# A change to a kernel

A Trainium2 kernel in raw Bass. Each change is traced through the code before it is run; then its result is given, and at the end why.

## The inputs

From the reference program:

~~~python
D_MODEL = 1024
BATCH = 1
SEQ = 1024
DEPTH = 2
GRID_W = 64
Q_BLOCK = 128
HEAD_DIM = 64
EPS = 1e-6
ROPE_THETA = 10000.0
A_HEADS = 8
A_KV_HEADS = 2
A_GROUPS = A_HEADS // A_KV_HEADS
A_Q = A_HEADS * HEAD_DIM
A_KV = A_KV_HEADS * HEAD_DIM
A_OUT = A_Q
B_HEADS = 8
B_NOPE = 64
B_ROPE = 32
B_V = 64
B_Q_LORA = 256
B_KV_LORA = 128
B_OUT = B_HEADS * B_V
C_HEADS = 16
C_KV_HEADS = 4
C_GROUPS = C_HEADS // C_KV_HEADS
C_Q = C_HEADS * HEAD_DIM
C_KV = C_KV_HEADS * HEAD_DIM
WINDOW = 128
EVEN_IN = A_Q + 2 * A_KV + A_OUT + B_Q_LORA + B_KV_LORA + B_ROPE + B_OUT
EVEN_MIX = A_OUT + B_OUT
ODD_IN = C_Q + 2 * C_KV + C_Q
ODD_MIX = C_Q
N_EVEN = (DEPTH + 1) // 2
N_ODD = DEPTH // 2
DEPTH_2 = 1
CHUNK = 64
D_MIX = D_MODEL
D_LRU = D_MIX // 2
LRU_BLOCKS = 8
LRU_BLOCK = D_LRU // LRU_BLOCKS
CONV_WIDTH = 4
LRU_C = 8.0
GLA_HEADS = 4
GLA_DV = (D_MIX - D_LRU) // GLA_HEADS
GLA_DK = GLA_DV // 2
GLA_K = GLA_HEADS * GLA_DK
GLA_V = GLA_HEADS * GLA_DV
GATE_RANK = 16
GATE_TAU = 16.0
def setup_inputs(seed=0):
    out = dict(first_inputs(seed))
    for name, value in second_inputs(seed + 1).items():
        if name != "x":
            out[name + "_2"] = value
    return out
def setup_inputs(seed=0):
    import zlib
    import numpy as np
    out = dict(_drawn_inputs(seed))
    spreads = {}
    factors = {'norm_w': 8.0,
     'a_q_norm': 8.0,
     'a_k_norm': 8.0,
     'b_q_lora_norm': 8.0,
     'b_kv_lora_norm': 8.0,
     'c_sink': 8.0,
     'norm1_2': 2.899,
     'lru_ba_2': 36.326,
     'lru_bi_2': 32.542,
     'gla_b_alpha_2': 8.0,
     'gla_norm_2': 6.818,
     'norm2_2': 4.29,
     'final_norm_2': 7.767,
     'conv_b_2': 3.217}
    for name, (base, spread) in spreads.items():
        noise = np.random.default_rng([zlib.crc32(name.encode()), seed]).standard_normal(out[name].shape)
        drawn = base * np.exp(spread * noise) if base else spread * noise
        out[name] = __import__('jax').numpy.asarray(drawn.astype(out[name].dtype))
    for name, factor in factors.items():
        out[name] = (out[name] * factor).astype(out[name].dtype)
    return out
~~~

## The kernel

This version passes the check below. Parts that the changes do not touch are left out, as marked.

~~~python
from contextlib import ExitStack
import numpy as np
import concourse.bass as bass
from concourse import mybir
F32 = mybir.dt.float32
F32R = mybir.dt.float32r
ALU = mybir.AluOpType
ACT = mybir.ActivationFunctionType
AX_X = mybir.AxisListType.X
P = 128
SEQ = 1024
DM = 1024
# ... lines 13 to 47 left out
    at = angles(tok, B_ROPE)
# ... lines 49 to 56 left out
    at, where = 0, {}
# ... lines 58 to 61 left out
class Signal:
    def __init__(self, sem, known):
        self.sem, self.known, self.n, self.values = sem, known, 0, {}
    def up(self, *key, by=1):
        self.n += by
        self.values[key] = self.n
        return self.sem, by
    def landed(self, *key):
        return self.up(*key, by=16)
    def at(self, *key):
        return self.sem, (1 if self.known is None else self.known[key])
    def all_so_far(self):
        return self.sem, self.n
    def steps(self, *names):
        return [Step(self, name) for name in names]
# ... lines 77 to 79 left out
    def up(self, *key):
        return self.chain.up(self.name, *key)
    def at(self, *key):
        return self.chain.at(self.name, *key)
# ... lines 84 to 87 left out
def build(nc, d, where, known):
# ... lines 89 to 91 left out
    def signal(name):
        signals[name] = Signal(ctx.enter_context(nc.semaphore(name)), known[name] if known else None)
        return signals[name]
# ... lines 95 to 132 left out
    class Stage:
        def __init__(self, x, squares, high, low):
            self.x, self.sq, self.high, self.low = x, squares, high, low
# ... lines 136 to 175 left out
    def pool_low(t):
        raw, high, low = places(t)
        pool.wait_ge(*w_high.at(t))
        pool.tensor_tensor(low[:, :, :], raw[:, :, :], high[:, :, :].bitcast(F32), ALU.subtract).then_inc(*w_low.up(t))
    def pe_feature(t, k, high, low):
# ... lines 181 to 187 left out
        terms = ((both, high), (both, low)) if w.stacked else ((wh, high), (wh, low), (wl, high))
# ... lines 189 to 194 left out
    def pe_tile(t, high, low, made=None, beside=None):
        for k in range(tiles[t].kt):
            if made:
                pe.wait_ge(*made(k))
            pe_feature(t, k, high, low)
            if beside:
                beside(k)
    def pe_two_tiles(first, second, high, low, made):
        for k in range(DT - 2):
            pe.wait_ge(*made(k))
            pe_feature(first, k, high, low)
            pe_feature(second, k, high, low)
        for t in (first, second):
            for k in range(DT - 2, DT):
                pe.wait_ge(*made(k))
                pe_feature(t, k, high, low)
# ... lines 211 to 232 left out
    B_PARTS = [("n", 0), ("k", 0), ("r", 0), ("r", 1), ("n", 1), ("k", 1), ("n", 2), ("k", 2), ("n", 3), ("k", 3)]
# ... lines 234 to 293 left out
    def dve_spread(n, rc, at=FIRST, spot=None):
# ... lines 295 to 299 left out
    def pe_spread(n, at=FIRST, spot=None, bank=6):
# ... lines 301 to 307 left out
    def dve_normalize(n, gain, shift, turned=None, at=FIRST, plain=None):
        dve.wait_ge(*spread_turned.at(turned or n))
        for f in range(DT + 1):
# ... lines 311 to 317 left out
            if f:
                p = f - 1
                dve.wait_ge(*n_high.at(n, p))
                dve.scalar_tensor_tensor(at.low[:, p, :], T1[:, p % 2, :], shift[:, p:p + 1] if shift is not None else 0.0,
# ... lines 322 to 500 left out
    def dve_start():
# ... lines 502 to 525 left out
        dve.tensor_tensor(MOD[:, 0:16], ps[:, 4, 0:16], col["ada_b"][:, 0:16], ALU.add).then_inc(*mod_made.up(0, "sum", "first"))
        dve.wait_ge(*mod_made.at(0, "sum", "first"))
# ... lines 528 to 565 left out
    CQH, CQL = place("CQH", 35, [P, 2, SEQ], F32R), place("CQL", 15, [P, 2, SEQ], F32R)
    CKH, CKL = place("CKH", 23, [P, 1, SEQ], F32R), place("CKL", 27, [P, 1, SEQ], F32R)
    KRR = place("KRR", 31, [P, SEQ])
    tables_in = signal("tables_in")
    rope_mm, rope_turned = signal("rope_pe").steps("mm", "turned")
    rope_swapped = [signal("rope_swapped0"), signal("rope_swapped1")]
    rope_copied, rope_sr = signal("rope_act").steps("copied", "sr")
    rope_ms, rope_rc, rope_spread, rope_parts, rope_added, rope_done = signal("rope_dve").steps(
        "ms", "rc", "spread", "parts", "added", "done")
    va_turned, va_copied, krs_high, krs_low = signal("va_turned"), signal("va_copied"), signal("krs_high"), signal("krs_low")
    lat_summed, lat_turned = signal("lat_pe").steps("summed", "turned")
    lat_copied, lat_sr, lat_high = signal("lat_act").steps("copied", "sr", "high")
    lat_ms, lat_rc, lat_spread, lat_scaled, lat_low = signal("lat_dve").steps("ms", "rc", "spread", "scaled", "low")
# ... lines 579 to 830 left out
    mixed, ri_wide, v_high, v_low, pool_gated, pool_q_high, *pool_lows = pool_made.steps(
        "mixed", "ri_wide", "v_high", "v_low", "gated", "q_high", "q_low", "k_low", "r_low")
    first_lows = signal("first_low").steps("q_low", "k_low", "r_low")
# ... lines 834 to 1147 left out
    def pe_b_proj():
        pe.wait_ge(*e_done.at("A", N - 1))
        pe.wait_ge(*uv_low.at())
        for i, t in enumerate(B_PROJ):
            high, low = (CKH, CKL) if B_PARTS[i][0] == "k" else (CQH, CQL)
            pe_tile(t, high, low)
# ... lines 1154 to 1213 left out
        def beside(s):
            if s == 18:
                pool_in_turn()
                pool_low(EVEN_OUT[0])
                pool.wait_ge(*w_low.at(EVEN_OUT[0]))
        pool_dense(B, beside)
    def sp_even_out():
        sp.wait_ge(*rope_added.at("B1"))
        sp_weights(EVEN_OUT[0])
        sp.wait_ge(*mixed.at("B", N // 2 - 1))
        sp_weights(EVEN_OUT[1])
        sp.dma_start(X[:, :, :], d["spill"]).then_inc(*x_back.landed(0))
        for t in EVEN_OUT[2:]:
            sp_weights(t)
    def pe_even_out():
        pe.wait_ge(*e_done.at("B", N - 1))
        pe_stay_awake(14, 2 * (EVEN_OUT[0] % 2))
        for f, t in enumerate(EVEN_OUT):
            pe_tile(t, HH, HL, made=(lambda k: m_low.at(0, k)) if f == 0 else None)
        pe_stay_awake(8, 4)
        pe_token_sums(1, 4)
        pe_stay_awake(5, 5)
        pe_spread(1)
        pe_stay_awake(13, 0)
    def act_even_out():
        act.wait_ge(*mixed.at("B", N // 2 - 1))
        act_split_mix(0, lambda f: MIX[:, f, :])
        act_out_tiles(EVEN_OUT, 1)
        act_root(1)
    def pool_even_out():
        pool_in_turn()
        for t in EVEN_OUT[1:]:
            pool_low(t)
    def dve_even_out():
        dve.wait_ge(*mixed.at("B", N // 2 - 1))
        dve_split_mix(0, lambda f: MIX[:, f, :])
        dve_no_squares(1)
        dve.wait_ge(*x_back.at(0))
        for f, t in enumerate(EVEN_OUT[:-1]):
            dve_residual(t, f, MOD[:, 16:24])
            dve_add_square(1, f)
        dve_last_residual(EVEN_OUT[-1], MOD[:, 16:24])
        for h in range(2):
            dve_add_last_square(1, h)
        dve.wait_ge(*tok_summed.at(1))
        dve_inverse_root(1, ps[:, 4, 0:TT], RC)
        dve_spread(1, RC)
    QC, KC = place("QC", 3, [P, DT, SEQ]), place("KC", 35, [P, 2, SEQ])
    VC, VFC = place("VC", 43, [P, TT, C_KV * HD]), place("VFC", 51, [P, 2, SEQ])
    vc_turned, vc_copied = signal("vc_turned"), signal("vc_copied")
    soft = signal("soft")
    GATE67 = place("GATE67", 103.5, [P, 26, SEQ])
    def mix_of(f):
        return GATE67[:, 25 * (f - 6), :] if f >= 6 else MIX[:, f, :]
    def mix_pair(i, n):
        return GATE67[:, 0:26:25, rows(n)] if i == C_KV - 1 else MIX[:, 2 * i:2 * i + 2, rows(n)]
    NB, ORING, K1, K2, T_1, T_2 = 8, 4, slice(0, DT // 2), slice(DT // 2, DT), halves(0), halves(1)
    ONE, TWO, THREE, FOUR, FIVE, SIX, SEVEN = range(1, 8)
    O_ORDER = [(THREE, FIVE, TWO, SIX, FOUR, SEVEN, ONE)] * (NB - 1) + [(SEVEN, ONE, THREE, FIVE, TWO, SIX, FOUR)]
    O_STEPS = [(j, o) for j in range(NB) for o in O_ORDER[j]]
    O_SUMS = {FIVE: ((0, 0), (0, 1), ALU.add), TWO: ((1, 0), (1, 1), ALU.add), ONE: ((0, 0), (1, 1), ALU.add),
              SEVEN: ((0, 1), (1, 1), ALU.subtract), SIX: ((1, 0), (0, 0), ALU.subtract)}
    O_PLAIN = {THREE: (0, 0), FOUR: (1, 1)}
    O_SHARES = {ONE: ((0, 0, 1), (1, 1, 1)), TWO: ((1, 0, 1), (1, 1, -1)), THREE: ((0, 1, 1), (1, 1, 1)),
                FOUR: ((0, 0, 1), (1, 0, 1)), FIVE: ((0, 1, 1), (0, 0, -1)), SIX: ((1, 1, 1),), SEVEN: ((0, 0, 1),)}
    EARLY, LATE = ODD_KV[2] % 2, ODD_KV[3] % 2
    O_RAW = place("O_RAW", 79.5, [P, DT, SEQ])
    O_HIGH = place("O_HIGH", 79.5, [P, DT, SEQ], F32R)
    O_S3, O_S3R = place("O_S3", 59, [P, 2, DT // 2, HALF], F32R), place("O_S3R", 67, [P, DT // 2, HALF])
    O_W = [[place("O_W00", 111.5, [P, DT, P]), place("O_W01", 115.5, [P, DT, P])],
           [place("O_W10", 127.5 + 4 * LATE, [P, DT, P]), place("O_W11", 135.5 + 4 * LATE, [P, DT, P])]]
    O_SLOT = (119.5, 123.5, 127.5 + 4 * EARLY, 135.5 + 4 * EARLY)
    O_WH = [place(f"O_WH{i}", kb, [P, DT // 2, P], F32R) for i, kb in enumerate(O_SLOT)]
    O_WL = [place(f"O_WL{i}", kb + 2, [P, DT // 2, P], F32R) for i, kb in enumerate(O_SLOT)]
    O_WS = [place(f"O_WS{i}", kb + 2, [P, DT // 2, P]) for i, kb in enumerate(O_SLOT)]
    GST = place("GST", 51, [P, 2, SEQ])
    O_RSUM = {THREE: O_S3R[:, :, :], SIX: O_RAW[:, K1, T_2], FOUR: O_RAW[:, K2, T_1], ONE: O_RAW[:, K2, T_2], SEVEN: O_RAW[:, K1, T_1]}
    O_X = {THREE: (O_S3[:, 0], O_S3[:, 1]), FIVE: (HH[:, K2, T_2], HL[:, K2, T_2]), TWO: (HH[:, K1, T_1], HL[:, K1, T_1]),
           SIX: (HH[:, K1, T_2], HL[:, K1, T_2]), FOUR: (HH[:, K2, T_1], HL[:, K2, T_1]),
           SEVEN: (O_HIGH[:, K1, T_2], O_HIGH[:, K1, T_1]), ONE: (O_HIGH[:, K2, T_1], O_HIGH[:, K2, T_2])}
# ... lines 1294 to 1302 stand in the diff
        return len(O_ORDER[j]) * (j + 1) - 1
    def od_sharers(j, g, n):
        return [o for o in O_ORDER[j] if any(share[:2] == (g, n) for share in O_SHARES[o])]
    def od_moved(j, o, g, n):
        return (od_copied if od_sharers(j, g, n)[0] == o else od_added).at(j, o, g, n)
    def od_whole(j, g, n):
        return od_moved(j, od_sharers(j, g, n)[-1], g, n)
    def od_out(j, g, n):
        return GST[:, g, halves(n)] if j < C_KV else QC[:, 2 * (j - C_KV) + g, halves(n)]
    def od_block(j, g, c):
        return O_W[j % 2][g][:, (K1, K2)[c], :]
    def sp_odd_pair(j):
        if j >= 2:
            sp.wait_ge(*od_wlow.at(od_end(j - 2)))
        elif j == 1:
            sp.wait_ge(*w_used.at(ODD_KV[3]))
        else:
            sp.wait_ge(*n_low.at(1, DT - 1))
            sp.wait_ge(*od_raw.at(DT - 1))
        c0 = O_G + 2 * P * j if j < C_KV else O_Q + 2 * P * (j - C_KV)
        for g in range(2):
            for dst, src in cols(odd_in, c0 + g * P)(O_W[j % 2][g][:, :, :]):
                sp.dma_start(dst, src).then_inc(*ow_in[j % 2].landed(j, g))
    def sp_gates_out(j):
        for g in range(2):
            sp.wait_ge(*gate_made.at(j, g))
            sp.dma_start(d["gates"][:, 2 * j + g, :], GST[:, g, :]).then_inc(*gates_out[g].landed(j))
    def sp_gates_in():
        for f in range(8):
            if f == 0:
                sp.wait_ge(*od_used.at(od_step(NB - 1, SEVEN)))
                for g in range(2):
                    sp.wait_ge(*gates_out[g].at(C_KV - 1))
            elif f == 4:
                sp.wait_ge(*od_used.at(od_step(NB - 1, ONE)))
            elif f == 7:
                sp.wait_ge(*od_used.at(od_end(NB - 1)))
            sp.dma_start(mix_of(f), d["gates"][:, f, :]).then_inc(*gates_in[f // 2].landed(f))
    def sp_odd_proj():
        for t in ODD_KV[:3]:
            sp_weights(t)
        sp.wait_ge(*ev_dve.at(EVEN_OUT[-1]))
        sp.dma_start(d["spill"], X[:, :, :]).then_inc(*x_spilled.landed(1))
        sp_weights(ODD_KV[3])
        sp.dma_start(AWAY[:, :], const("away")).then_inc(*c_tables.landed(0))
        sp.dma_start(SLOPE[:, :], const("slopes")).then_inc(*c_tables.landed(1))
        sp.dma_start(SINK[:, :], d["c_sink"][0:1, :].to_broadcast([P, C_HEADS])).then_inc(*c_tables.landed(2))
        for j in range(NB):
            sp_odd_pair(j)
            if 2 <= j < 2 + C_KV:
                sp_gates_out(j - 2)
        sp_gates_in()
    def pe_odd_free(q):
        j, o = O_STEPS[q]
        for g, n, _ in O_SHARES[o]:
            pe.wait_ge(*od_moved(j, o, g, n))
    def pe_odd_product(q):
        j, o = O_STEPS[q]
        bank = q % 8
        pe.wait_ge(*od_wlow.at(q))
        if q >= 8:
            pe_odd_free(q - 8)
        elif bank < 4:
            pe.wait_ge(*evicted(ODD_KV[2 + (bank // 2 != EARLY)]))
        else:
            pe.wait_ge(*vc_copied.at(bank // 2 - 2))
        high, low = O_X[o]
        for k in range(DT // 2):
            if j == 0 and o in O_RSUM and k % 2 == 0:
                pe.wait_ge(*od_low.at(o, k // 2))
            for m, (w, x) in enumerate(((O_WH, high), (O_WH, low), (O_WL, high))):
                last = pe.matmul(ps[:, bank, :], w[q % ORING][:, k, :], x[:, k, :], start=(k == 0 and m == 0),
                                 stop=(k == DT // 2 - 1 and m == 2))
        last.then_inc(*od_used.up(q))
    def pe_odd_proj():
        pe_two_tiles(ODD_KV[0], ODD_KV[1], HH, HL, lambda k: n_low.at(1, k))
        pe_tile(ODD_KV[2], HH, HL)
        pe_tile(ODD_KV[3], HH, HL)
        for q in range(len(O_STEPS)):
            pe_odd_product(q)
            if q < 2:
                pe.wait_ge(*ev_act.at(ODD_KV[2 + q]))
                for t in range(TT):
                    last = pe.transpose(pair(4 + 2 * q)[:, rows(t)], VFC[:, q, rows(t)], IDENT[:, :])
                last.then_inc(*vc_turned.up(q))
    def act_odd_high(o):
        for i in range(2):
            act.wait_ge(*od_sum.at(o, i))
            if o == THREE:
                act.wait_ge(*w_used.at(ODD_KV[0]))
            elif o in (SIX, FOUR):
                act.wait_ge(*w_used.at(ODD_KV[3]))
            else:
                act.wait_ge(*od_low.at(SIX if o == SEVEN else FOUR, i))
            c = slice(2 * i, 2 * i + 2)
            act.activation(O_X[o][0][:, c, :], O_RSUM[o][:, c, :], ACT.Copy).then_inc(*od_high.up(o, i))
# ... lines 1399 to 1405 stand in the diff
            if q >= ORING:
                act.wait_ge(*od_used.at(q - ORING))
            else:
                act.wait_ge(*w_used.at(ODD_KV[2]))
                act.wait_ge(*w_low.at(ODD_KV[3]))
            src = od_block(j, *O_PLAIN[o])
        act.activation(O_WH[q % ORING][:, :, :], src, ACT.Copy).then_inc(*od_whigh.up(q))
    def act_odd_copies(q):
        j, o = O_STEPS[q]
        act.wait_ge(*od_used.at(q))
        for g, n, sign in O_SHARES[o]:
            if od_sharers(j, g, n)[0] == o:
                if j == 0:
                    act.wait_ge(*vc_turned.at(1))
                elif j < C_KV:
                    act.wait_ge(*gates_out[g].at(j - 1))
                else:
                    act.wait_ge(*x_spilled.at(1))
                act.activation(od_out(j, g, n), ps[:, q % 8, :], ACT.Copy, scale=float(sign)).then_inc(*od_copied.up(j, o, g, n))
    def act_odd_gates(j):
        for g in range(2):
            for n in range(2):
                act.wait_ge(*od_whole(j, g, n))
            act.activation(GST[:, g, :], GST[:, g, :], ACT.Silu).then_inc(*gate_made.up(j, g))
    def act_odd_proj():
        act_two_tiles(ODD_KV[0])
        def plain(f):
            act.activation(O_RAW[:, f, :], T1[:, f % 2, :], ACT.Identity, bias=MOD[:, 24 + f:25 + f]).then_inc(*od_raw.up(f))
        act_normalize(1, MOD[:, 24:32], plain=plain)
        act_high(ODD_KV[2])
        act.activation(SP8[:, 0, :], col["lambda"], ACT.Abs).then_inc(*soft.up("abs"))
        act.wait_ge(*soft.at("abs"))
        act.activation(SP8[:, 1, :], SP8[:, 0, :], ACT.Exp, scale=-1.0).then_inc(*soft.up("exp"))
        for i in range(2):
            act_evict(ODD_KV[i], KC[:, i, :], scale=HD ** -0.5)
        act_high(ODD_KV[3])
        act_odd_high(THREE)
        for q in range(ORING - 1):
            act_odd_weight(q)
        for i in range(2):
            act_evict(ODD_KV[2 + i], VFC[:, i, :])
        act_odd_high(SIX)
        act_odd_high(FOUR)
        act_odd_weight(ORING - 1)
        act_odd_high(SEVEN)
        act_odd_high(ONE)
        for q, (j, o) in enumerate(O_STEPS):
            s = q % len(O_ORDER[0])
            if ORING <= q + ORING - 1 < len(O_STEPS):
                act_odd_weight(q + ORING - 1)
            if s == 0 and 1 <= j <= C_KV:
                act_odd_gates(j - 1)
            if s < 2 and j < C_KV:
                continue
            for p in range(3 if s == 2 and j < C_KV else 1):
                act_odd_copies(q - (2 - p if s == 2 and j < C_KV else 0))
            if j == NB - 1 and s == 3:
                act_c_keys(0)
            elif j == NB - 1 and s in (4, 5):
# ... lines 1465 to 1471 stand in the diff
        if q >= ORING:
            pool.wait_ge(*od_used.at(q - ORING))
        else:
            pool.wait_ge(*w_used.at(ODD_KV[2]))
            pool.wait_ge(*w_low.at(ODD_KV[3]))
        pool.tensor_tensor(O_WS[q % ORING][:, :, :], od_block(j, *a), od_block(j, *b), op).then_inc(*od_wsum.up(q))
    def pool_odd_low(q):
        j, o = O_STEPS[q]
        pool.wait_ge(*od_whigh.at(q))
        src = O_WS[q % ORING][:, :, :] if o in O_SUMS else od_block(j, *O_PLAIN[o])
        pool.tensor_tensor(O_WL[q % ORING][:, :, :], src, O_WH[q % ORING][:, :, :].bitcast(F32),
                           ALU.subtract).then_inc(*od_wlow.up(q))
    def pool_odd_proj():
        for t in ODD_KV:
            pool_low(t)
        pool_odd_sum(0)
        for q in range(len(O_STEPS)):
            if q + 1 < len(O_STEPS):
                pool_odd_sum(q + 1)
            pool_odd_low(q)
        pool.wait_ge(*od_wlow.at(od_end(NB - 1)))
        pool.wait_ge(*c_tables.at(2))
        for hd in range(4):
            pool_c_bias(0, hd)
            pool.wait_ge(*c_bias.at(0, hd))
    def dve_odd_sum(o):
        for i in range(2):
            c, e = slice(2 * i, 2 * i + 2), slice(DT // 2 + 2 * i, DT // 2 + 2 * i + 2)
            r11, r12, r21, r22 = O_RAW[:, c, T_1], O_RAW[:, c, T_2], O_RAW[:, e, T_1], O_RAW[:, e, T_2]
            if o == THREE:
                dve.wait_ge(*od_raw.at(DT // 2 + 2 * i + 1))
                dve.wait_ge(*w_used.at(ODD_KV[0]))
                a, b, op = r12, r22, ALU.subtract
            elif o == SIX:
                dve.wait_ge(*od_sum.at(THREE, i))
                a, b, op = r11, r12, ALU.add
            elif o == FOUR:
                a, b, op = r21, r11, ALU.subtract
            elif o == ONE:
                dve.wait_ge(*od_sum.at(THREE, i))
                a, b, op = r11, r22, ALU.add
            else:
                for before in (SIX, FOUR, ONE):
                    dve.wait_ge(*od_sum.at(before, i))
                a, b, op = r21, r22, ALU.add
            dve.tensor_tensor(O_RSUM[o][:, c, :], a, b, op).then_inc(*od_sum.up(o, i))
    def dve_odd_low(o):
        for i in range(2):
            c = slice(2 * i, 2 * i + 2)
            dve.wait_ge(*od_high.at(o, i))
            dve.tensor_tensor(O_X[o][1][:, c, :], O_RSUM[o][:, c, :], O_X[o][0][:, c, :].bitcast(F32),
                              ALU.subtract).then_inc(*od_low.up(o, i))
    def dve_odd_adds(q):
        j, o = O_STEPS[q]
        for g, n, sign in O_SHARES[o]:
            sharers = od_sharers(j, g, n)
            i = sharers.index(o)
            if i:
                dve.wait_ge(*od_used.at(q))
                for share in O_SHARES[o]:
                    if od_sharers(j, *share[:2])[0] == o:
                        dve.wait_ge(*od_copied.at(j, o, *share[:2]))
# ... lines 1534 to 1539 stand in the diff
        dve.tensor_scalar(SP8[:, 2, :], SP8[:, 1, :], 2.0, None, ALU.add).then_inc(*soft.up("two"))
        dve.wait_ge(*soft.at("two"))
        dve.reciprocal(SP8[:, 3, :], SP8[:, 2, :]).then_inc(*soft.up("over"))
        dve.wait_ge(*soft.at("over"))
        dve.tensor_tensor(SP8[:, 4, :], SP8[:, 1, :], SP8[:, 3, :], ALU.mult).then_inc(*soft.up("z"))
        dve.wait_ge(*soft.at("z"))
        dve.tensor_tensor(SP8[:, 5, :], SP8[:, 4, :], SP8[:, 4, :], ALU.mult).then_inc(*soft.up("zz"))
        dve.memset(SP8[:, 6, :], 1.0 / (2 * terms + 1)).then_inc(*soft.up("sum", terms))
        dve.wait_ge(*soft.at("zz"))
        for k in range(terms - 1, -1, -1):
            dve.wait_ge(*soft.at("sum", k + 1))
            dve.tensor_tensor(SP8[:, 6, :], SP8[:, 6, :], SP8[:, 5, :], ALU.mult).then_inc(*soft.up("times", k))
            dve.wait_ge(*soft.at("times", k))
            dve.tensor_scalar(SP8[:, 6, :], SP8[:, 6, :], 1.0 / (2 * k + 1), None, ALU.add).then_inc(*soft.up("sum", k))
        dve.wait_ge(*soft.at("sum", 0))
        dve.tensor_tensor(SP8[:, 6, :], SP8[:, 6, :], SP8[:, 4, :], ALU.mult).then_inc(*soft.up("atanh"))
        dve.tensor_scalar(SP8[:, 7, :], lam, -1.0, 0.0, ALU.mult, ALU.max).then_inc(*soft.up("max"))
        dve.wait_ge(*soft.at("max"))
        dve.scalar_tensor_tensor(SP8[:, 7, :], SP8[:, 6, :], 2.0, SP8[:, 7, :], ALU.mult, ALU.add).then_inc(*soft.up("plus"))
        dve.wait_ge(*soft.at("plus"))
        for j, f in enumerate((-LRU_C, -2 * LRU_C, LRU_C)):
            dve.tensor_scalar(NSP[:, j, :], SP8[:, 7, :], f, None, ALU.mult).then_inc(*soft.up("scaled", j))
    def dve_odd_proj():
        dve_normalize(1, GS[:, 1, :], MOD[:, 24:32], plain=od_raw)
        for o in (THREE, SIX, FOUR, ONE, SEVEN):
            dve_odd_sum(o)
            if o == SIX:
                dve_odd_low(THREE)
        dve_odd_low(SIX)
        dve_odd_low(FOUR)
        for f in range(2):
            dve.wait_ge(*vc_turned.at(f))
# ... lines 1572 to 1578 stand in the diff
        dve.wait_ge(*c_tables.at(2))
        dve.tensor_scalar(NSINK[:, :], SINK[:, :], -1.0, None, ALU.mult).then_inc(*c_sinks.up())
        for r in range(2):
            dve.wait_ge(*c_key_high.at(0, r))
            dve.tensor_tensor(C_KL[0][rows(r, HD), :], KC[0:HD, 0, :], C_KH[0:HD, 0, :].bitcast(F32),
                              ALU.subtract).then_inc(*c_key_low0.up(0, r))
        for t in range(2):
            dve.wait_ge(*c_query_high.at(t))
            dve.tensor_tensor(C_QL[:, t, :], QC[:, t, :], C_QH[t][:, :].bitcast(F32), ALU.subtract).then_inc(
                *c_query_low0.up(t))
    NG = C_KV * TT
    NU = 2 * NG
    C_KH, C_QL = place("C_KH", 59, [P, C_KV, SEQ], F32R), place("C_QL", 3, [P, DT, SEQ], F32R)
    C_KL = [place(f"C_KL{i}", kb, [P, SEQ], F32R) for i, kb in enumerate((107.5, 149.75, 153.75, 157.75))]
    C_QH = [place(f"C_QH{i}", kb, [P, SEQ], F32R) for i, kb in enumerate((51, 55, 161.75, 165.75))]
    C_VS = place("C_VS", 169.75, [P, 2, TT, P], F32R)
    C_PTH, C_PTL = place("C_PTH", 177.75, [P, 2, 3, 4, P], F32R), place("C_PTL", 189.75, [P, 2, 3, 4, P], F32R)
    C_SB, C_PR = place("C_SB", 143.5, [P, 4, WIN + 1]), place("C_PR", 133.5, [P, 4, WIN + 1])
    C_OT, C_O2 = place("C_OT", 139.53125, [P, HALF]), [place("C_O20", 141.53125, [P, 2 * P]), place("C_O21", 117.75, [P, 2 * P])]
    AWAY, C_RID, C_G = place("AWAY", 75, [P, WIN]), place("C_RID", 76.5, [P, 2 * P]), place("C_G", 77.5, [P, 2, 2 * P])
    BF = [place("BF0", 111.5, [P, 4, WIN]), place("BF1", 127.5, [P, 4, WIN])]
    C_RS, C_RI, C_NM = (place(n, 117.5 + 0.03125 * i, [P, 2, 4]) for i, n in enumerate(("C_RS", "C_RI", "C_NM")))
    c_tables = signal("c_tables")
    c_scored, c_turned, c_spread, c_summed = signal("c_scored"), signal("c_turned"), signal("c_spread"), signal("c_summed")
    c_biased, c_low, c_inverse, c_gated, c_added, c_key_low0, c_query_low0, c_sinks = signal("c_dve").steps(
        "biased", "low", "inverse", "gated", "added", "key_low0", "query_low0", "sinks")
    c_raised, c_high, c_moved, c_key_high, c_query_high, c_sink = signal("c_act").steps(
        "raised", "high", "moved", "key_high", "query_high", "sink")
    c_pool = signal("c_pool")
    c_mixed, c_wide, c_bias, c_v_high, c_values, c_key_low, c_query_low = c_pool.steps(
        "mixed", "wide", "bias", "v_high", "values", "key_low", "query_low")
    def window(n):
        lo, hi = max(n - 1, 0), min(n + 2, TT)
        return lo, hi, (P if n == 0 else 0)
    def key_low_of(i):
        return (c_key_low if i else c_key_low0).at(i, 1)
    def query_low_of(t):
        return (c_query_low if t >= 2 else c_query_low0).at(t)
    def c_pool_in_turn():
        pool.wait_ge(*c_pool.all_so_far())
    def pe_c_scores(u):
        g, p = u // 2, u % 2
        i, n = g // TT, g % TT
        lo, hi, _ = window(n)
        w, t, keys = (hi - lo) * P, 2 * i + p, slice(lo * P, hi * P)
        if n == 0:
            if p == 0:
                pe.wait_ge(*key_low_of(i))
            pe.wait_ge(*query_low_of(t))
        high, low = C_QH[t % 4], C_QL[:, t, :]
        for m, (q, k) in enumerate(((high, C_KH[:, i, :]), (low, C_KH[:, i, :]), (high, C_KL[i]))):
            for j in range(2):
                if u and m == 0:
                    pe.wait_ge(*c_biased.at(u - 1, j))
                r = rows(j, HD)
                last = pe.matmul(ps[:, j, 0:w], q[r, rows(n)], k[r, keys], start=(m == 0), stop=(m == 2))
                if m == 2:
                    last.then_inc(*c_scored.up(u, j))
    def pe_c_turn(u):
        p = u % 2
        lo, hi, _ = window(u // 2 % TT)
        nk = hi - lo
        pe.wait_ge(*c_raised.at(u, 1))
        if u >= 2:
            pe.wait_ge(*c_low.at(u - 2))
        for j in range(2):
            for k in range(nk):
                last = pe.transpose(ps[:, 2 + 2 * p + j, rows(k)], C_PR[:, 2 * p + j, rows(3 - nk + k)], IDENT[:, :])
        last.then_inc(*c_turned.up(u))
    def pe_c_spread(g):
        pe.wait_ge(*c_wide.at(g))
        if g:
            pe.wait_ge(*c_gated.at(g - 1))
        for t in range(2):
            last = pe.transpose(ps[:, 7, rows(t)], C_RID[:, rows(t)], IDENT[:, :])
        last.then_inc(*c_spread.up(g))
    def pe_c_values(g):
        i, n = g // TT, g % TT
        lo, hi, _ = window(n)
        pe.wait_ge(*c_low.at(2 * g + 1))
# ... lines 1659 to 1667 left out
    def pe_attention_c():
        last = len(O_STEPS)
# ... lines 1670 to 1706 left out
    def dve_c_low(u):
        low, turned = of_pair(u, C_PTL)
        high, _ = of_pair(u, C_PTH)
        dve.wait_ge(*c_high.at(u))
        dve.tensor_tensor(low, turned, high.bitcast(F32), ALU.subtract).then_inc(*c_low.up(u))
# ... lines 1712 to 1726 left out
    def dve_c_add(g):
# ... lines 1728 to 1730 left out
        for e in range(2):
            high, low = (x.rearrange("p (t e n) -> p e t n", t=2, e=2)[:, e]
                         for x in (ps[0:HD, 6, :], C_OT[0:HD, :]))
            last = dve.tensor_tensor(C_O2[g % 2][rows(e, HD), :].rearrange("p (t n) -> p t n", t=2), high, low, ALU.add)
# ... lines 1735 to 1749 left out
    def act_c_keys(i):
        base = (i % 2) * HD
        if i == 0:
            act.wait_ge(*od_used.at(od_step(NB - 1, THREE)))
# ... lines 1754 to 1787 left out
    def act_attention_c():
        act.wait_ge(*od_used.at(od_end(NB - 1)))
# ... lines 1790 to 1849 left out
    def pool_attention_c():
        pool.wait_ge(*od_used.at(od_end(NB - 1)))
# ... lines 1852 to 1956 left out
    lru_r, lru_i, lru_e, lru_th, lru_rt = signal("lru_act").steps("r", "i", "e", "th", "rt")
    lru_conv, lru_ix, lru_sq, lru_x, lru_h = signal("lru_dve").steps("conv", "ix", "sq", "x", "h")
    gla_mm, kd_turned, v_turned, state_mm = signal("gla_pe").steps("mm", "kd_turned", "v_turned", "state_mm")
    gla_z, gla_abs, gla_exp, gla_ln, gla_dec, gla_decay, v_copied = signal("gla_act").steps(
        "z", "abs", "exp", "ln", "dec", "decay", "v_copied")
    gla_lg, gla_bc, gla_left, gla_kd, kd_copied, state = signal("gla_dve").steps(
        "lg", "bc", "left", "kd", "kd_copied", "state")
    o_mm, o_sums, o_turned = signal("o_pe").steps("mm", "sums", "turned")
    o_sq, o_sr = signal("o_act").steps("sq", "sr")
    o_moved, o_ms, o_rc, o_spread, o_done, gate_mixed = signal("o_dve").steps("moved", "ms", "rc", "spread", "done", "mixed")
# ... lines 1967 to 2328 left out
        act_out_tiles(S_OUT, 3, more, at=LAST)
# ... lines 2330 to 2345 left out
        dve_last_residual(t, at=LAST)
# ... lines 2347 to 2662 left out
    def dve_add(j, name, after, dst, a, b, op=ALU.add, copied=None, waits=()):
# ... lines 2664 to 2751 left out
    x_gained, out_act = signal("end_act").steps("gained", "out")
# ... lines 2753 to 2893 left out
~~~

## The check

Each version is built for the chip and then run in the instruction-level simulator with its race detector on. The run must end, and the outputs must be finite and agree with the reference within bounds. A version can fail by a data race, a semaphore race, a deadlock, NaN or inf, wrong values, a read of memory that it has not written, or a refusal by the build. The simulator fills memory that was never written with NaN and refuses most reads of bytes that still belong to an earlier tile.

## Change 1, to the kernel above

~~~diff
--- before.py
+++ after.py
@@ -1294,9 +1294,11 @@
     ow_in, od_used = [signal("od_w_in0"), signal("od_w_in1")], signal("od_used")
     od_wsum, od_wlow = signal("od_pool").steps("wsum", "wlow")
     od_raw, od_high, od_whigh, od_copied, gate_made = signal("od_act").steps("raw", "high", "whigh", "copied", "gate")
-    od_sum, od_low, od_added = signal("od_dve").steps("sum", "low", "added")
+    od_sum, od_low, od_added, od_wsum_dve = signal("od_dve").steps("sum", "low", "added", "wsum")
     gates_out = [signal("gates_out0"), signal("gates_out1")]
     gates_in = [signal(f"gates_in{i}") for i in range(C_KV)]
+    def od_sum_on_dve(q):
+        return q >= ORING and O_STEPS[q][1] in (SIX, SEVEN, TWO)
     def od_step(j, o):
         return O_STEPS.index((j, o))
     def od_end(j):
@@ -1399,7 +1401,7 @@
     def act_odd_weight(q):
         j, o = O_STEPS[q]
         if o in O_SUMS:
-            act.wait_ge(*od_wsum.at(q))
+            act.wait_ge(*(od_wsum_dve if od_sum_on_dve(q) else od_wsum).at(q))
             src = O_WS[q % ORING][:, :, :]
         else:
             act.wait_ge(*ow_in[j % 2].at(j, 1))
@@ -1465,7 +1467,7 @@
                 act_c_query(s - 4)
     def pool_odd_sum(q):
         j, o = O_STEPS[q]
-        if o not in O_SUMS:
+        if o not in O_SUMS or od_sum_on_dve(q):
             return
         a, b, op = O_SUMS[o]
         pool.wait_ge(*ow_in[j % 2].at(j, 1))
@@ -1534,6 +1536,13 @@
                 dve.wait_ge(*od_moved(j, sharers[i - 1], g, n))
                 dve.tensor_tensor(od_out(j, g, n), od_out(j, g, n), ps[:, q % 8, :],
                                   ALU.add if sign > 0 else ALU.subtract).then_inc(*od_added.up(j, o, g, n))
+    def dve_odd_weight(q):
+        if q < len(O_STEPS) and od_sum_on_dve(q):
+            j, o = O_STEPS[q]
+            a, b, op = O_SUMS[o]
+            dve.wait_ge(*ow_in[j % 2].at(j, 1))
+            dve.wait_ge(*od_used.at(q - ORING))
+            dve.tensor_tensor(O_WS[q % ORING][:, :, :], od_block(j, *a), od_block(j, *b), op).then_inc(*od_wsum_dve.up(q))
     def dve_softplus():
         lam, terms = col["lambda"], 9
         dve.wait_ge(*soft.at("exp"))
@@ -1572,7 +1581,10 @@
             dve.tensor_copy(VC[:, :, rows(f)], pair(4 + 2 * f).rearrange("p (t n) -> p t n", t=TT)).then_inc(*vc_copied.up(f))
         dve_odd_low(SEVEN)
         dve_odd_low(ONE)
+        dve_odd_weight(ORING)
         for q, (j, o) in enumerate(O_STEPS):
+            if q > 1:
+                dve_odd_weight(q + ORING - 1)
             dve_odd_adds(q)
             if q == od_end(1):
                 dve_softplus()
~~~

### Trace

1. The diff, hunk by hunk.
 - Signals: `od_dve` gains a fourth step, `od_wsum_dve`. `od_sum_on_dve(q)` is true for q >= 4 with o in SIX, SEVEN, TWO.
 - `act_odd_weight`: the wait ahead of reading `O_WS[q % 4]` picks `od_wsum_dve` or `od_wsum`.
 - `pool_odd_sum`: returns early for those q.
 - `dve_odd_weight(q)`: new. It reads two `O_W[j % 2]` blocks, writes `O_WS[q % 4]`, and increments `od_dve`.
 - `dve_odd_proj`: calls `dve_odd_weight(ORING)` before the loop, and `dve_odd_weight(q + 3)` before `dve_odd_adds(q)` for q > 1.

2. Numbering of steps. For j = 0 the order gives q0 THREE, q1 FIVE, q2 TWO, q3 SIX, q4 FOUR, q5 SEVEN, q6 ONE. For j = 1: q7 THREE, q8 FIVE, q9 TWO, q10 SIX, q11 FOUR, q12 SEVEN, q13 ONE. For j = 7: q49 SEVEN, q50 ONE, q51 THREE, q52 FIVE, q53 TWO, q54 SIX, q55 FOUR. The DVE therefore takes q5, 9, 10, 12, 16, and so on to 49, 53, 54.

3. Is every moved sum issued exactly once? `dve_odd_weight(4)` meets FOUR and does nothing. Loop trips q = 2, 3, ... ask for 5, 6, ... and trip 52 asks for 55. Trips 53 to 55 ask for 56 to 58, cut by `q < len(O_STEPS)`. Sums for q1, q2 and q3 (FIVE, TWO, SIX below ORING) stay on Pool. Each moved q is covered once, and Pool skips it by the same predicate.

4. Is the slot free when the DVE writes it? For q5 the slot is 1, last used by q1. The readers of `O_WS[1]` are the ACT copy giving `od_whigh` 1 and Pool's `pool_odd_low(1)` giving `od_wlow` 1. PE's product 1 begins with `pe.wait_ge(*od_wlow.at(q))`, and Pool's low 1 waited on `od_whigh.at(q)`. So `dve.wait_ge(*od_used.at(q - ORING))` covers both readers, and the write-after-read is ordered.

5. Do readers see the new sum? ACT waits on `od_wsum_dve`. Pool's low pass reads `O_WS` after `pool.wait_ge(*od_whigh.at(q))`, and that increment comes from the ACT instruction which itself waited on the sum. Ordered transitively.

6. Are the weight blocks still in place? The DVE waits `ow_in[j % 2].at(j, 1)`. The refill in `sp_odd_pair(j)` waits `od_wlow.at(od_end(j - 2))`, and Pool's lows follow every sum of that pair through `od_whigh`. The refill stays behind the DVE read.

7. Operand legality. Both inputs and the output are SBUF fp32 views over all 128 partitions starting at partition 0, so both inputs share a start quadrant. No PSUM operand is involved, and no new storage is placed.

8. Can the new producer on the DVE be reached? This is a queue question: ACT's read of the sum now depends on how far the DVE has come, and the DVE's adds depend on ACT's copies. ScalarE and VectorE queues are strict FIFO by the Trainium skill's PSUM page, so a blocked wait holds everything behind it.

9. ACT's order for j = 0. Trip q0: `ORING <= q + ORING - 1` is 4 <= 3, false; s = 0 and j < C_KV, so `continue`. Trip q1: `act_odd_weight(4)` is FOUR, a plain block, waiting on `od_used.at(0)`; then `continue`, with no copies. Trip q2: `act_odd_weight(5)` comes first, then `for p in range(3 ...)` runs `act_odd_copies` for q = 0, 1, 2. C_KV is 4 here, so both branches apply for j = 0.
 `act_odd_weight(5)`: o is SEVEN, which is in `O_SUMS`, and `od_sum_on_dve(5)` is true. ACT waits on `od_wsum_dve.at(5)` before any copy of q0 or q1.

10. The DVE's order for j = 0. `dve_odd_weight(4)` is empty. Trip q0, THREE: shares (0,1) and (1,1). The sharers of (0,1) are THREE, FIVE; those of (1,1) are THREE, TWO, SIX, ONE. THREE is index 0 in both, so `if i:` skips both.
 Trip q1, FIVE: `q > 1` is false, so no weight call. Shares are (0,1) and (0,0). For (0,1), i = 1. The DVE waits `od_used.at(1)`. The inner loop then finds FIVE first among the sharers of (0,0), which are FIVE, FOUR, SEVEN, ONE, so the DVE waits `od_copied.at(0, FIVE, 0, 0)`. After it comes `od_moved(0, THREE, 0, 1)`, which is `od_copied.at(0, THREE, 0, 1)`.
 Only trip q2 issues `dve_odd_weight(5)`.

11. Who supplies `od_copied.at(0, FIVE, 0, 0)`? Only `act_odd_copies(1)`, which ACT issues in trip q2 at p = 1, behind `act_odd_weight(5)`. That one waits for `od_wsum_dve` 5, which the DVE issues behind `dve_odd_adds(1)`. The cycle closes: ACT weight 5 -> DVE weight 5 -> DVE adds 1 -> ACT copies 1 -> ACT weight 5.

12. Could another increment open it? `od_wsum_dve.at(5)` is a value of the `od_dve` chain, counted after the `added` increment of FIVE's (0,1). The DVE is blocked before that increment, so the count is at least two short. Likewise `od_act` cannot reach the value for FIVE's copy, since `od_whigh` 5 and the copies come later on ACT. Pool no longer supplies sum 5, and its low 5 waits on `od_whigh` 5. PE's product 5 waits on `od_wlow` 5. No third engine helps.

13. Is this timing dependent? No: both waits sit in fixed program order. Step 9's delay of copies to s = 2 meets SEVEN at q + 3. Elsewhere: trip s = 6 (q6) asks ACT for weight 9 (TWO), needing DVE adds through q5, whose copies ACT made in trip q2; that one would pass. For j = 7 copies are made each trip, so trip 50 asking for 53 needs adds through 49, already copied.

14. Weighing. Slot reuse, visibility, weight lifetime, coverage and legality close at steps 3 to 7. The cycle of step 11 is certain on every schedule and arises at the first moved sum, q = 5, before any value produced by it could be wrong. The forecast is a hang in the odd projection, with ACT and the DVE each waiting on the other.

Verdict before the run: it deadlocks (chance of passing: 3 in 100).

### Result

The version deadlocked.

~~~text
DeadlockException: Deadlock detected!
simulate(): machine quiescent with 8 timeline(s) still parked — deadlock:
  Core 0: ACT waits for DVE, DVE waits for ACT.
  Core 0: ACT is stuck at I-16338 (Activation, kernel.py:1414): od_dve (Sem192) is 20 and must be >= 22. DVE I-20352 (TensorTensor, kernel.py:1537) would add 1, but comes 1 instruction after I-20351, where DVE is stuck; 85 more instructions would add to it.
  Core 0: DVE is stuck at I-20351 (EventSemaphore, just before kernel.py:1537): od_act (Sem191) is 23 and must be >= 27. ACT I-16338 (Activation, kernel.py:1414) would add 1, but ACT is stuck at it; 90 more instructions would add to it.
  Core 0: PE is stuck at I-6541 (EventSemaphore, just before kernel.py:1376): od_pool (Sem190) is 9 and must be >= 10. PL I-24020 (TensorTensor, kernel.py:1484) would add 1, but PL is stuck at it; 64 more instructions would add to it.
  Core 0: SP is stuck at I-559 (DMACopy, kernel.py:1327): od_pool (Sem190) is 9 and must be >= 11. PL I-24020 (TensorTensor, kernel.py:1484) would add 1, but PL is stuck at it; 64 more instructions would add to it.
  Core 0: PL is stuck at I-24020 (TensorTensor, kernel.py:1484): od_act (Sem191) is 23 and must be >= 24. ACT I-16338 (Activation, kernel.py:1414) would add 1, but ACT is stuck at it; 90 more instructions would add to it.
~~~

## Trying a fix

Step 11 found this cycle: `od_dve` 20 needs 22, the add and then sum 5, while `od_act` 23 needs 27 for FIVE's copy. The call `dve_odd_weight(q + ORING - 1)` set it off; the sum must precede `dve_odd_adds(1)`, and its counterparts in j = 1 to 3 likewise.

~~~diff
--- before.py
+++ after.py
@@ -1582,8 +1582,6 @@
         dve_odd_low(SEVEN)
         dve_odd_low(ONE)
-        dve_odd_weight(ORING)
         for q, (j, o) in enumerate(O_STEPS):
-            if q > 1:
-                dve_odd_weight(q + ORING - 1)
+            dve_odd_weight(q + ORING)
             dve_odd_adds(q)
             if q == od_end(1):
~~~

Sum q + 4 now precedes adds q, so sum 5 needs only `od_used` 1 and adds 0; THREE's adds are empty, also in j = 1 to 3. TWO, SIX and the sums of j = 7 need only copies that ACT has already issued. The new risk is an earlier wait on `ow_in`, but pair j waits only for the lows of pair j - 2 and an older gate store. Slot and refill waits are unchanged, so a pass is likely. Chance of passing: 92 in 100.

The patched version passed the check.

The run confirms that the cycle is gone and that no other fault shows in the simulator; the patched version was not run on a chip. The patch cures the fault by order alone and keeps every moved sum on the DVE. It gives up letting adds q run ahead of sum q + 4. In the forecast, "pair j waits only for the lows of pair j - 2" fails for pair 1, which waits for `w_used.at(ODD_KV[3])`, and for pair 0. Sum 5 also waits for `ow_in[0].at(0, 1)`, which "needs only" leaves out.

## Why change 1 failed

The rule is that a consumer's queue may not hold, behind its wait, anything that the producer's queue needs first. It comes from the code's waits plus the Trainium skill's PSUM page: ScalarE and VectorE queues are strict FIFO. Before the change Pool made this sum, and nothing in `pool_odd_proj` ahead of it waits on the delayed copies. A chip would hang by that reasoning; not run.

The trace in hindsight. The forecast was right. Step 11 decided it, with step 9 giving ACT's order and step 10 the DVE's. Step 4's list of readers is incomplete: `O_WL` and `O_WS` are both placed at `kb + 2`, so PE's product 1 reads the same bytes as `O_WL[1]`; `od_used` 1 covers that read too, so its conclusion stands. Step 12's "at least two short" is exactly two. The result bears out that no third engine opens the cycle, since Pool is itself parked. Step 13 sampled only places that pass; the same cycle would recur at q = 9, where `act_odd_weight(12)` precedes `act_odd_copies(7)` and `act_odd_copies(8)`, but the run stops earlier. The patched version issues sum 12 ahead of adds 8, so it lacks that too.

To carry over. When a producer moves to another in-order engine, lay both engines' program orders side by side, including trips where one defers work, and check that neither the moved instruction nor anything queued ahead of it waits, directly or through another engine, for something its consumer issues behind its own wait.
